# A change to a kernel

A Trainium2 kernel in raw Bass. Each change is traced through the code before it is run; then its result is given, and at the end why.

## The inputs

From the reference program:

~~~python
D_MODEL = 1024
BATCH = 1
SEQ = 256
DEPTH = 2
GRID_W = 64
CTX_LEN = 256
HEAD_DIM = 64
A_HEADS = 6
A_KV_HEADS = 2
A_GROUP = A_HEADS // A_KV_HEADS
WINDOW = 128
B_HEADS = 4
B_NOPE = 64
B_ROPE = 32
B_V = 64
B_Q_LORA = 256
B_KV_LORA = 128
C_HEADS = 6
C_KV_HEADS = 2
C_GROUP = C_HEADS // C_KV_HEADS
Q_BLOCK = 128
N_EXPERTS = 16
EXPERT_FF = 1024
CAPACITY_FACTOR = 2
N_BRANCHES = 3
ROPE_THETA = 10000.0
LN_EPS = 1e-5
RMS_EPS = 1e-6
ALPHA = (2 * DEPTH) ** 0.25
BETA = (8 * DEPTH) ** -0.25
A_SCALE = HEAD_DIM ** -0.5
B_SCALE = (B_NOPE + B_ROPE) ** -0.5
C_SCALE = HEAD_DIM ** -0.5
A_Q_W = A_HEADS * HEAD_DIM
A_KV_W = A_KV_HEADS * HEAD_DIM
C_Q_W = C_HEADS * HEAD_DIM
C_KV_W = C_KV_HEADS * HEAD_DIM
B_O_W = B_HEADS * B_V
IN_SIZES = (A_Q_W, A_KV_W, A_KV_W, B_Q_LORA, B_KV_LORA, B_ROPE, C_Q_W, C_KV_W, C_KV_W, N_BRANCHES * D_MODEL)
IN_W = sum(IN_SIZES)
BRANCH_W = A_Q_W + B_O_W + C_Q_W
kernel_name = "hybrid_diffusion_prefix_trunk"
def setup_inputs(seed: int = 0) -> dict:
    key = jax.random.key(seed)
    ks = jax.random.split(key, 24)
    nrm = lambda k, shape, scale: jax.random.normal(k, shape, jnp.float32) * scale
    gain = lambda k, shape: 1.0 + 0.02 * jax.random.normal(k, shape, jnp.float32)
    L = DEPTH
    return {
        "x": nrm(ks[0], (BATCH, SEQ, D_MODEL), 1.0),
        "c": nrm(ks[1], (BATCH, D_MODEL), 1.0),
        "ctx": nrm(ks[2], (BATCH, CTX_LEN, D_MODEL), 1.0),
        "c_ctx": nrm(ks[3], (D_MODEL,), 1.0),
        "w_ada": nrm(ks[4], (L, D_MODEL, 6 * D_MODEL), 0.5 * D_MODEL ** -0.5),
        "b_ada": nrm(ks[5], (L, 6 * D_MODEL), 0.01),
        "w_in": nrm(ks[6], (L, D_MODEL, IN_W), D_MODEL ** -0.5),
        "a_sink": nrm(ks[7], (L, A_HEADS), 0.5),
        "b_q_norm": gain(ks[8], (L, B_Q_LORA)),
        "b_kv_norm": gain(ks[9], (L, B_KV_LORA)),
        "b_w_uq": nrm(ks[10], (L, B_Q_LORA, B_HEADS * (B_NOPE + B_ROPE)), B_Q_LORA ** -0.5),
        "b_w_ukv": nrm(ks[11], (L, B_KV_LORA, B_HEADS * (B_NOPE + B_V)), B_KV_LORA ** -0.5),
        "c_q_norm": gain(ks[12], (L, HEAD_DIM)),
        "c_k_norm": gain(ks[13], (L, HEAD_DIM)),
        "w_branch": nrm(ks[14], (L, BRANCH_W, D_MODEL), A_Q_W ** -0.5),
        "w_out": nrm(ks[15], (L, D_MODEL, D_MODEL), BETA * D_MODEL ** -0.5),
        "ln1_g": gain(ks[16], (L, D_MODEL)),
        "ln1_b": nrm(ks[17], (L, D_MODEL), 0.01),
        "w_router": nrm(ks[18], (L, D_MODEL, N_EXPERTS), D_MODEL ** -0.5),
        "w_gate": nrm(ks[19], (L, N_EXPERTS, D_MODEL, EXPERT_FF), D_MODEL ** -0.5),
        "w_up": nrm(ks[20], (L, N_EXPERTS, D_MODEL, EXPERT_FF), D_MODEL ** -0.5),
        "w_down": nrm(ks[21], (L, N_EXPERTS, EXPERT_FF, D_MODEL), BETA * EXPERT_FF ** -0.5),
        "ln2_g": gain(ks[22], (L, D_MODEL)),
        "ln2_b": nrm(ks[23], (L, D_MODEL), 0.01),
    }
def setup_inputs(seed=0):
    import zlib
    import numpy as np
    out = dict(_drawn_inputs(seed))
    spreads = {}
    factors = {'ctx': 6.727,
     'c_ctx': 2.87,
     'b_ada': 8.0,
     'a_sink': 64.0,
     'b_q_norm': 8.0,
     'b_kv_norm': 8.0,
     'b_w_uq': 8.0,
     'b_w_ukv': 3.611,
     'c_q_norm': 8.0,
     'c_k_norm': 8.0,
     'ln1_b': 3.912,
     'ln2_b': 4.062}
    for name, (base, spread) in spreads.items():
        noise = np.random.default_rng([zlib.crc32(name.encode()), seed]).standard_normal(out[name].shape)
        drawn = base * np.exp(spread * noise) if base else spread * noise
        out[name] = __import__('jax').numpy.asarray(drawn.astype(out[name].dtype))
    for name, factor in factors.items():
        out[name] = (out[name] * factor).astype(out[name].dtype)
    return out
~~~

## The kernel

This version passes the check below. Parts that the changes do not touch are left out, as marked.

~~~python
import concourse.bass as bass
from concourse import mybir
from contextlib import ExitStack
F32 = mybir.dt.float32
F32R = mybir.dt.float32r
BF16 = mybir.dt.bfloat16
ALU = mybir.AluOpType
ACT = mybir.ActivationFunctionType
AX = mybir.AxisListType.X
P = 128
D = 1024
KT = D // P
# ... lines 13 to 16 left out
EXPERTS, CAP = 16, 32
# ... lines 18 to 20 left out
RING, SLOT = 10, 2048
KEPT = (8, 9)
# ... lines 23 to 44 left out
QKV_NEXT = [("P", 1, 0), ("N", 2), ("P", 1, 1), ("N", 3), ("P", 3, 0), ("N", 0), ("P", 3, 1), ("U", 0), ("N", 1),
            ("P", 2, 0), ("U", 1), ("TB", 0), ("U", 2), ("TB", 1)] + QKV_STEPS[18:]
QUERY_SPLITS = 8
# ... lines 48 to 54 stand in the diff
RAISE_AT = 7
SCATTER_AT = {8: 0, 10: 1, 13: 2, 16: 3}
SCATTERS = [4, 4, 4, 3, 1]
RESIDUAL_AT, ROWS_ONTO_AT = 14, {15: [12, 13], 16: [14]}
LAST_BANKS = (6, 7)
EXTRAS = [("A", 8192), ("A", 10240), ("B", 0), ("B", 2048), ("A", 2048), ("A", 4096), ("A", 6144), ("X", 0),
          ("hT", 0), ("hT", 2048)]
ABOVE, BELOW, EARLY_B, LATE_B, LOW, MID, HIGH, TOKENS, EARLY_H, LATE_H = range(RING, RING + len(EXTRAS))
AT_ONCE = {0: [ABOVE, BELOW, EARLY_B, LATE_B], 1: [ABOVE, BELOW, EARLY_B, LATE_B, *KEPT]}
AHEAD = {EARLY_B: ("down", 0, 0), LATE_B: ("down", 0, 1)}
UNTIL = {0: {EARLY_B: ("down", 0), LATE_B: ("down", 0), LOW: ("into", 3), MID: ("into", 7), HIGH: ("into", 7),
             EARLY_H: ("into", 3), LATE_H: ("into", 5)},
         1: {EARLY_B: ("down", 0), LATE_B: ("down", 0), LOW: ("into", 7), EARLY_H: ("into", 3), LATE_H: ("into", 5)}}
WEIGHT_AT = 3
FIRST_WIDTH = 512
FIRST_BANKS = (4, 5)
PAIRS = [("A", 0), ("A", 1), ("A", 2), ("B", 0), ("B", 2), ("C", 0), ("C", 1), ("C", 2)]
def head_at(j, h):
    br, first = PAIRS[j]
    return first + (h if br == "B" else 3 * h)
def trunk(nc, x, c, ctx_in, c_ctx, w_ada, b_ada, w_in, a_sink, b_q_norm, b_kv_norm, b_w_uq, b_w_ukv, c_q_norm,
          c_k_norm, w_branch, w_out, ln1_g, ln1_b, w_router, w_gate, w_up, w_down, ln2_g, ln2_b, consts, out):
    es = ExitStack()
    with es:
        def sb(name, shape):
            return es.enter_context(nc.sbuf_tensor(name, shape, F32))
        def sem(name):
            return es.enter_context(nc.semaphore(name))
# ... lines 83 to 92 left out
        X = fixed("X", [P, 4, D])
        hT = fixed("hT", [P, KT, 512])
        A = fixed("A", [P, 13312])
        B = fixed("B", [P, 4096])
# ... lines 97 to 99 left out
        h_hi = fixed("h_hi", [P, KT, 512], F32R, "ring", KEPT[0] * SLOT)
        query_hi = [fixed("query_hi_a", [P, 4, 512], F32R, "A"), fixed("query_hi_p", [P, 4, 512], F32R, "PR")]
        h_lo = fixed("h_lo", [P, KT, 512], F32R, "hT")
        o_hi = fixed("o_hi", [P, KT, 512], F32R, "A", 8192)
        o_lo = fixed("o_lo", [P, KT, 512], F32R, "B")
# ... lines 105 to 117 left out
        psum = es.enter_context(nc.psum_tensor("psum", [P, 8, 512], F32))
        mod_all = nc.dram_tensor("mod_all", (DEPTH, 2, 48, P), F32).ap()
        def part(t, at, *shape):
            n = 1
            for s in shape:
                n *= s
            v = t[:, at:at + n]
            if len(shape) == 2:
                v = v.rearrange("p (a b) -> p a b", b=shape[1])
            if len(shape) == 3:
                v = v.rearrange("p (a b c) -> p a b c", b=shape[1], c=shape[2])
            return v
# ... lines 130 to 136 left out
        iota1 = cst[:, C_IOTA:C_IOTA + CAP]
        qT = {"A": part(A, 0, 3, 512), "C": part(A, 3072, 3, 512), "B": part(A, 6144, 4, 512)}
# ... lines 139 to 144 stand in the diff
            return hi, h_lo[:, :, cols]
        def chosen(l, e):
            m = CAP * len(streams(l))
            return part(A, KT * 4 * m * (e // 4), KT, 4 * m)[:, :, e % 4 * m:(e % 4 + 1) * m]
        def chosen_rows(l, lo, hi, k, i):
            m = CAP * len(streams(l))
            groups = A[:, KT * m * lo:KT * m * hi].rearrange("p (g k e m) -> p g k e m", k=KT, e=4, m=m)
            return groups[:, :, k, :, CAP * i:CAP * i + CAP]
# ... lines 153 to 160 left out
        oT = part(B, 0, KT, 512)
# ... lines 162 to 167 left out
        bias_rows, cin = part(A, 0, P)[0:48 * DEPTH, :], part(A, 128, P)[0:2 * KT, :]
# ... lines 169 to 197 left out
        norm_par_in = sem("norm_par_in")
# ... lines 199 to 214 left out
        masks_ready = sem("masks_ready")
        max_ready = sem("max_ready")
# ... lines 217 to 222 stand in the diff
        aff_shifted = sem("aff_shifted")
        aff_exp = sem("aff_exp")
# ... lines 225 to 236 left out
        groups = {}
        fills, drains = [0] * 8, [0] * 8
        turn = [0]
        rotation = list(range(6))
# ... lines 241 to 247 left out
        def filled(eng, key):
            b, n, _ = groups[key]
            eng.wait_ge(bank_filled[b], n)
            return b
        def drained(eng, key):
            b, _, n = groups[key]
            eng.wait_ge(bank_drained[b], n)
        def second(eng, key):
            b, _, n = groups[key]
# ... lines 257 to 264 left out
        def tiles(l):
            return [t for s in streams(l) for t in (2 * s, 2 * s + 1)]
        def turn_in(l, kind, t):
            early = kind in ("H", "N") or kind in (("P", 1), ("P", 3))
            return EARLY_TILES[l].index(t) if early else t
        def first_tile(l):
            return sum(len(tiles(i)) for i in range(l))
# ... lines 272 to 274 left out
            return CAP * lo, w, 512 // (w * len(streams(l))) if part else 2
        def first_splits(l):
# ... lines 277 to 283 stand in the diff
            at = first_splits(l) + 15 + 2 * n
            return [at, at + 1]
        def split_order(l):
            f = first_splits(l)
            out = []
            for s in range(6):
                before = list(range(early_splits(l)[-1] + 1, f)) if s == 0 else []
# ... lines 291 to 294 left out
                else:
                    before += out_splits(l, 0)
                out.append((before, after))
            return out
        def units(l, s):
            return [(4 * n + 2 * q + h, j, h, q) for n, j in enumerate(PAIR_ORDER) for q in (0, 1) for h in (0, 1)]
# ... lines 301 to 314 left out
        def row_tiles(l):
            M = CAP * len(streams(l))
            return [(n, n * M + i * CAP, s) for n in range(P // M) for i, s in enumerate(streams(l))]
        @block.tensor
        def _(pe):
            def begin(key, takers=1, bank=None):
                b = rotation[turn[0] % len(rotation)] if bank is None else bank
                if bank is None:
                    turn[0] += 1
                if drains[b]:
                    pe.wait_ge(bank_drained[b], drains[b])
                fills[b] += 1
                drains[b] += takers
                groups[key] = (b, fills[b], drains[b])
                return b
# ... lines 330 to 362 left out
            def filled_event(key):
                b, n, _ = groups[key]
                return bank_filled[b], n
# ... lines 366 to 374 left out
            def may_hold(l, slot, what, e):
                name, last = UNTIL[l].get(slot, ("into", EXPERTS + 1))
                step = 2 * e if what != "down" else 2 * e + 3
                return step <= (2 * last if name == "into" else 2 * last + 3)
            def load_expert(l, after=None, slot=None, key=None):
                if key is None:
                    key = next(k for k in keys[l] if (l, k) not in loaded)
                what, e, kp = key
                if slot is None and waiting:
                    slot, after = waiting.pop(0)
                while slot is None:
# ... lines 386 to 394 left out
            def load_tokens(l):
                load_expert(l, filled_event(("hT", l, 1, 1)), TOKENS)
            def load_early(l):
# ... lines 398 to 404 stand in the diff
                waiting.extend([(LATE_H, filled_event(("R", l))), (EARLY_H, filled_event(("R", l)))])
            def close_slots():
# ... lines 407 to 421 left out
            def query_piece(src, i):
                n = load(src, 4, 512)
                m = take() if i is None else None
                lo = part(ring_r[:, slot_of[n], :], 0, 4, 512)
                hi = part(ring_r[:, slot_of[m], :], 0, 4, 512) if i is None else query_hi[i][:, :, :]
                splits[0].append((pieces[n], hi, lo, hi.bitcast(F32), (n, m)))
                return len(splits[0]), (n, m), hi, lo
            def split_rows(l, src, hi, lo, t):
                cols = slice(t * P, (t + 1) * P)
                splits[l].append((src[:, :, cols], hi[:, :, cols], lo[:, :, cols], hi[:, :, cols].bitcast(F32), None))
# ... lines 432 to 440 left out
            def mm3(o, a_hi, a_lo, b_hi, b_lo, first, last):
                mm(o, a_hi, b_hi, first, False)
                mm(o, a_hi, b_lo, False, False)
                return mm(o, a_lo, b_hi, False, last)
# ... lines 445 to 461 left out
            def first_products(q, kk):
                if kk == 0:
                    begin(("ada", 0, "first", q), bank=ADA_BANK)
                cols = slice(FIRST_WIDTH * q, FIRST_WIDTH * q + FIRST_WIDTH)
# ... lines 466 to 477 left out
            def first_turn(q):
                drained(pe, ("ada", 0, "first", q))
# ... lines 480 to 521 left out
            h_split, query_held = {}, {}
            def query_products(ch, t):
# ... lines 524 to 531 left out
                for i, (number, held, w_hi, w_lo) in enumerate(query_held[ch]):
                    pe.wait_ge(split_low, split_base(0) + number)
                    for k in range(4 * i, 4 * i + 4):
                        cols = slice(t * P, (t + 1) * P)
# ... lines 536 to 543 left out
            def qkv(l, steps):
                all_held = weights_held.setdefault(l, {})
                for step in steps:
# ... lines 547 to 552 left out
                    if kind == "H":
                        pe.wait_ge(x_ready, 2 * first_tile(l - 1) + len(tiles(l - 1)) + o + 1)
# ... lines 555 to 614 left out
            def attention(l, s, step):
                nk = 2 if s == 0 else 4
                us = units(l, s)
                for i in range(len(us) + 5):
                    if s == streams(l)[0] and i in LATE_TURNS:
                        qkv(l, LATE_TURNS[i])
                    for u, j, h, q in us[i:i + 2] if i % 2 == 0 else ():
                        br, first = PAIRS[j]
# ... lines 623 to 629 left out
                        if u % 4 == 0 and (j == 0 or PAIRS[j - 1][0] != br):
                            for tt in range(4):
                                drained(pe, (f"T{br}k" if br == "B" else f"T{br}r", l, tt))
# ... lines 633 to 653 left out
                    if i >= 5 and us[i - 5][0] % 4 == 3:
# ... lines 655 to 658 left out
                        br, h0 = PAIRS[j]
                        for k in range(nk):
                            for h in (0, 1):
                                col = HD * (h0 + h if br == "B" else h)
                                p = pT[:, (2 * (u // 4) + h) % 4, :].rearrange("p (k q) -> p k q", q=256)
                                ins = mm(psum[HD * h:HD * h + HD, b, 0:256], V[br][:, k, col:col + HD], p[:, k, :],
# ... lines 665 to 667 left out
            def gates(l):
                ts = tiles(l)
                base = split_base(l)
                o_split = {}
                ready = [0]
                def need(number):
                    if number > ready[0]:
                        ready[0] = number
                        pe.wait_ge(split_low, base + number)
                sets = [(n, br) for n in (0, 1) for br in range(3)]
                def gate_pieces(n, br):
                    at = GATE_COL + br * D + n * 512
                    return [split_piece(l, [w_in[l, 512 * h:512 * h + 512, at:at + 512]], 4, 512) for h in (0, 1)]
                def branch_rows(n, br):
                    lo, hi = (P * k for k in BRANCH_TILES[br])
                    m = w_branch[l, lo:hi, n * 512:n * 512 + 512]
                    if br == 1:
                        return [m]
                    return tuple((slice(HD * g, HD * g + HD), m[192 * g:192 * g + 192, :].rearrange("(k p) n -> p k n", p=HD))
# ... lines 687 to 700 stand in the diff
                    if (n, br) == (0, 0):
                        for t in ts:
                            o_split[t] = split_rows(l, oT, o_hi, o_lo, t)
                    banks = {}
                    for h in (0, 1):
                        number, m, w_hi, w_lo = wg[h]
                        for t in ts:
                            cols = slice(t * P, (t + 1) * P)
# ... lines 709 to 717 stand in the diff
                                event = end(ins, b)
                        if h == 0:
# ... lines 720 to 723 left out
                    number, m, w_hi, w_lo = wb
                    for t in ts:
# ... lines 726 to 733 stand in the diff
                    freed[m] = freed[m + 1] = event
                gates_done[l] = event
            def project_and_route(l):
                ts = tiles(l)
                last = len(ts) - 1
                R = EXPERTS * len(streams(l))
                base = split_base(l)
                wo = [[split_piece(l, [w_out[l, 512 * h:512 * h + 512, 512 * n:512 * n + 512]], 4, 512)
                       for h in (0, 1)] for n in (0, 1)]
                load_at_once(l)
                scores = begin(("R", l), bank=TURN_BANK)
                def turn(i):
                    pe.wait_ge(merged_ready, first_tile(l) + i + 1)
# ... lines 747 to 765 stand in the diff
                            freed[m] = freed[m + 1] = event
                        if n == 1:
                            projected[l] = event
                def turn_tokens(i):
                    if i == last or l:
                        throw_away(WARM_LAST if l and i == last else WARM_TURN)
                    pe.wait_ge(x_ready, 2 * first_tile(l) + i + 1)
                    x_transposes("h2T", l, ts[i])
                def score(i):
# ... lines 775 to 777 left out
                    if i == last or l:
                        throw_away(WARM_SCORE)
                    col = R * (t % 2) + EXPERTS * (t // 2 - streams(l)[0])
                    for k in range(KT):
                        if l and i == last - 1 and k == KT // 2:
                            throw_away(WARM_HALF)
                        if k % 4 == 0:
                            drained(pe, ("h2T", l, t, k // 4))
# ... lines 786 to 797 stand in the diff
                        turn_tokens(i - 1)
                    if i >= 2:
                        score(i - 2)
                open_slots(l)
                score(last - 1)
                turn_tokens(last)
                end(score(last), scores)
            def gather_rows(l, part, k0):
                lo, w, per = gather_cut(l, part)
                b = begin(("XS", l, part, k0))
# ... lines 808 to 815 left out
            def gather(l, part):
                for k0 in range(0, KT, gather_cut(l, part)[2]):
                    gather_rows(l, part, k0)
            def choose(l):
# ... lines 820 to 823 left out
                b = begin(("PT", l))
# ... lines 825 to 831 left out
                pe.wait_ge(onehot_ready, 2 * first_tile(l) + len(tiles(l)))
            def experts(l):
                M = CAP * len(streams(l))
                G = P // M
# ... lines 836 to 871 left out
                def rows_onto(e):
                    pe.wait_ge(y_ready, EXPERTS * l + e + 1)
                    last = e == EXPERTS - 1
# ... lines 875 to 897 left out
                def scatter_rows(g, j, ts, banks):
                    e, last = 4 * g + j, j == SCATTERS[g] - 1
# ... lines 900 to 937 left out
                for e in range(EXPERTS + 1):
# ... lines 939 to 942 left out
                    if e == 0:
                        pe.wait_ge(onehot_ready, 2 * (first_tile(l) + len(tiles(l))))
                    if e == min(TURN_AT):
                        pe.wait_ge(weighted_ready, first_tile(l) + len(tiles(l)))
# ... lines 947 to 1013 left out
        def _(sp):
            sp.dma_start(ident, consts[:, C_ID:C_ID + P]).then_inc(consts_in, 16)
            for dst, src, n, after in stream:
# ... lines 1017 to 1021 left out
                if not isinstance(src, (list, tuple)):
                    sp.dma_start(dst, src).then_inc(landed, 16)
                    continue
                if isinstance(src, tuple):
                    for where, rows in src:
                        sp.dma_start(dst[where], rows).then_inc(landed, 16)
                    continue
                if len(src) == 1:
                    sp.dma_start(dst, src[0].rearrange("(k p) n -> p k n", p=P)).then_inc(landed, 16)
# ... lines 1031 to 1042 left out
            for i, t in enumerate(tiles(DEPTH - 1)):
                sp.wait_ge(x_ready, 2 * first_tile(DEPTH) - len(tiles(DEPTH - 1)) + i + 1)
                sp.dma_start(out[0, i * P:(i + 1) * P, :], X[:, t, :]).then_inc(out_stored, 16)
            sp.wait_ge(out_stored, 16 * len(tiles(DEPTH - 1)))
        @block.gpsimd
        def _(pool):
# ... lines 1049 to 1059 left out
            def norm_par(l, second):
                g, b = ((ln2_g, ln2_b) if second else (ln1_g, ln1_b))
                pool.dma_start(norm_g, row(g[l, :])).then_inc(norm_par_in, 16)
                pool.dma_start(norm_b, row(b[l, :])).then_inc(norm_par_in, 16)
                if not second:
                    for s in (0, 1):
                        pool.dma_start(gate_of[s], row(mod_all[l, s, 8 * G1:8 * G1 + 8, :].rearrange("c p -> (c p)"))) \
                            .then_inc(norm_par_in, 16)
# ... lines 1068 to 1070 left out
                for n in range(D // w):
                    for s in streams(l):
                        cut = mod_all[l, s, 8 * G2:8 * G2 + 8, :].rearrange("c p -> (c p)")[n * w:(n + 1) * w]
                        pool.dma_start(gate_y[at:at + CAP, 0:w],
                                       cut.rearrange("(a n) -> a n", a=1).partition_broadcast(CAP)) \
                            .then_inc(norm_par_in, 16)
                        at += CAP
            for l in range(DEPTH):
# ... lines 1079 to 1096 left out
                pool.wait_ge(x_ready, 2 * first_tile(l) + len(tiles(l)))
                norm_par(l, True)
        @block.scalar
        def _(act):
            act.dma_start(cin[0:KT, :], c_ctx.rearrange("(k p) -> k p", p=P)).then_inc(c_in, 16)
            act.dma_start(cin[KT:2 * KT, :], c[0, :].rearrange("(k p) -> k p", p=P)).then_inc(c_in, 16)
# ... lines 1103 to 1115 left out
            def first_move(q):
                b = filled(act, ("ada", 0, "first", q))
                nc.scalar.copy(modrow[:, 256 * q:256 * q + 256], psum[:, b, 0:256]).then_inc(bank_drained[b], 1)
            def ada_move(l, third):
# ... lines 1120 to 1124 left out
                nc.scalar.copy(modrow, psum[:, b, :]).then_inc(bank_drained[b], 1)
            def ada_hook(step):
# ... lines 1127 to 1129 left out
                if "rows" in due:
# ... lines 1131 to 1138 left out
                    nc.scalar.copy(mod_rows[:, :], psum[0:96, b, 0:P]).then_inc(bank_drained[b], 1)
# ... lines 1140 to 1149 left out
            def qkv(l, steps, late=False):
                turns = 0
                for step in steps:
                    kind, t = step[0], step[-1]
                    cut = l == DEPTH - 1 and t < 2
                    cols = slice(t * P, (t + 1) * P)
# ... lines 1156 to 1166 left out
                    if kind == "P" and step[1] == 1:
# ... lines 1168 to 1170 left out
                        if cut:
                            run(nc.scalar.activation(sq[:, 0:128], psum[:, b, 384:512], ACT.Square,
                                                     accum_out=small[:, 1:2]))
                            nc.scalar.copy(V["A"][:, t, :], psum[:, b, 0:P]).then_inc(bank_drained[b], 1)
# ... lines 1175 to 1189 left out
                    if kind == "P" and step[1] == 3:
                        b = filled(act, ("P", l, 3, t))
                        nc.scalar.copy(V["C"][:, t, :], psum[:, b, 32:160]).then_inc(bank_drained[b], 1)
# ... lines 1193 to 1201 left out
                    if kind == "N":
                        b = filled(act, ("N", l, t))
                        first = 2 if cut else 0
# ... lines 1205 to 1221 left out
                    if kind in ("TA", "TC"):
                        if not cut:
# ... lines 1224 to 1226 left out
                            nc.scalar.copy(kT[kind[1]][:, cols], psum[:, b, 384:512]).then_inc(bank_drained[b], 1)
                        else:
                            b = filled(act, (kind + "r", l, t))
                            nc.scalar.copy(kT[kind[1]][:, cols], psum[:, b, 0:P]).then_inc(bank_drained[b], 1)
# ... lines 1231 to 1235 left out
            def attention(l, s, step):
                nk = 2 if s == 0 else 4
                us = units(l, s)
                for i in range(len(us) + 5):
                    if s == streams(l)[0] and i in TURNED_LATE:
                        qkv(l, TURNED_LATE[i])
                    if i < len(us):
                        u, j, h, q = us[i]
                        br, head = PAIRS[j][0], head_at(j, h)
# ... lines 1245 to 1249 left out
                        if br == "A":
# ... lines 1251 to 1258 left out
                    if 3 <= i < len(us) + 3:
# ... lines 1260 to 1265 left out
                        nc.scalar.copy(p[:, 0:nk, q * P:(q + 1) * P],
                                       psum[:, b, 0:nk * P].rearrange("p (k q) -> p k q", k=nk)) \
                            .then_inc(bank_drained[b], 1)
                    if i >= 5 and us[i - 5][0] % 4 == 3:
                        j = us[i - 5][1]
# ... lines 1271 to 1278 stand in the diff
                if where:
                    n, m = where
                    act.wait_ge(slot_filled[slot_of[n]], counts[n])
                    if m is not None and prior[m] is not None:
                        act.wait_ge(*freed[prior[m]])
                nc.scalar.copy(hi, src).then_inc(split_high, 1)
# ... lines 1285 to 1297 left out
            for l in range(DEPTH):
                n_gates = 6 * first_tile(l)
# ... lines 1300 to 1307 left out
                for (before, after), (n, br) in zip(split_order(l), [(n, br) for n in (0, 1) for br in range(3)]):
                    for i in before:
                        high(l, i)
                    for t in tiles(l):
                        b = filled(act, ("G", l, n, br, t))
# ... lines 1313 to 1316 left out
                        nc.scalar.activation(sg[:, i % 4, :], psum[:, b, :], ACT.Sigmoid) \
                            .then_inc(bank_drained[b], 1)
# ... lines 1319 to 1331 stand in the diff
                norm_root(2 * first_tile(l) + 1)
                for i, t in enumerate(ts):
                    between = l == DEPTH - 1 and i < len(ts) - 1
                    modulated("h2T", l, t, SC2, SH2, (0,) if between or i == len(ts) - 1 else (0, 1))
                    if i < len(ts) - 1:
                        norm_root(2 * first_tile(l) + i + 2)
# ... lines 1338 to 1342 left out
                M = CAP * len(streams(l))
                def gathered(part):
                    lo, w, per = gather_cut(l, part)
                    for k0 in range(0, KT, per):
                        b = filled(act, ("XS", l, part, k0))
                        at = 0
                        for k in range(k0, k0 + per):
                            for i, s in enumerate(streams(l)):
# ... lines 1351 to 1366 left out
                for e in range(EXPERTS):
# ... lines 1368 to 1378 left out
                    nc.scalar.copy(hidT[:, e % 2, 0:Wd], psum[:, b, 0:Wd]).then_inc(bank_drained[b], 1)
# ... lines 1380 to 1383 left out
        def _(dve):
# ... lines 1385 to 1390 left out
            def mark(sem):
                V_.engine_nop().then_inc(sem, 1)
            def first_columns(q):
# ... lines 1394 to 1396 left out
                for s in (0, 1):
                    dst = modcol[:, 0, s, 0:16].rearrange("p (c q g j) -> p c q g j", c=2, q=2, g=2)[:, :, q, :, :]
                    ins = V_.tensor_tensor(dst, src[:, :, :, :, s], bias, ALU.add)
                run(ins)
                mark(bank_drained[b])
# ... lines 1402 to 1404 left out
            def ada_columns(l, third):
# ... lines 1406 to 1408 left out
                dst = modcol[:, l, :, 16 * third:16 * third + 16]
# ... lines 1410 to 1413 left out
                mark(bank_drained[b])
# ... lines 1415 to 1459 left out
            def qkv(l, steps, late=False):
                turns = 0
                for step in steps:
# ... lines 1463 to 1472 left out
                    if kind == "P" and step[1] == 1:
# ... lines 1474 to 1479 left out
                        first = 1 if cut else 0
# ... lines 1481 to 1490 left out
                        mark(bank_drained[b])
                    if kind == "P" and step[1] == 3:
# ... lines 1493 to 1500 left out
                        else:
                            rope(t, psum[:, b, 0:ROPE_B], [(krr[:, t, :], lambda v: v[:, 0:ROPE_B])], 1, 8)
                            mark(bank_drained[b])
                    if kind == "U":
# ... lines 1505 to 1508 left out
                        if not cut:
# ... lines 1510 to 1513 left out
                            else:
# ... lines 1515 to 1518 left out
                                mark(bank_drained[b])
# ... lines 1520 to 1526 left out
                    if kind == "P" and step[1] == 0:
# ... lines 1528 to 1534 left out
                        mark(bank_drained[b])
                        mark(qk_ready)
                    if kind == "P" and step[1] == 2:
# ... lines 1538 to 1549 left out
                        mark(bank_drained[b])
# ... lines 1551 to 1574 left out
            def attention(l, s, step):
                nk = 2 if s == 0 else 4
                us = units(l, s)
                for i in range(len(us) + 5):
                    if s == streams(l)[0] and i in ROTATED_LATE:
                        qkv(l, ROTATED_LATE[i], late=True)
                    if i < len(us):
                        u, j, h, q = us[i]
                        br, head = PAIRS[j][0], head_at(j, h)
                        b = filled(dve, ("S", l, s, u))
                        c4 = 64 + 4 * (u % 4)
                        if br == "A":
# ... lines 1587 to 1596 left out
                    if 1 <= i < len(us) + 1:
# ... lines 1598 to 1600 left out
                        if PAIRS[j][0] == "A":
                            run(V_.tensor_tensor(small[:, c4 + 2:c4 + 3], small[:, c4 + 2:c4 + 3],
                                                 small[:, c4 + 1:c4 + 2], ALU.add))
# ... lines 1604 to 1609 stand in the diff
                    dve.wait_ge(std_ready, n)
                V_.bn_aggr(small[:, 41:43], stats[:, t, :, :].rearrange("p a b -> p (a b)")).then_inc(var_ready, 1)
                dve.wait_ge(std_ready, n + 1)
                run(V_.reciprocal(small[:, 46:47], small[:, 43:44]))
                run(V_.scalar_tensor_tensor(xt, xt, small[:, 41:42], norm_g, ALU.subtract, ALU.mult))
                run(V_.scalar_tensor_tensor(X[:, t, :], xt, small[:, 46:47], norm_b, ALU.mult, ALU.add))
                mark(x_ready)
            def low(l, i):
# ... lines 1618 to 1623 stand in the diff
                    b = second(dve, ("M", l, t, j))
                    V_.tensor_tensor(lo[:, 4 * j:4 * j + 4, :], psum[:, b, :].rearrange("p (k q) -> p k q", k=4),
                                     hi[:, 4 * j:4 * j + 4, :].bitcast(F32), ALU.subtract) \
                        .then_inc(bank_drained[b], 1)
            def residual(l, t, n):
                b = filled(dve, ("Y", l, t, n))
                half, xh = gated_y[:, n, :], X[:, t, 512 * n:512 * n + 512]
                V_.tensor_tensor(half, psum[:, b, :], gate_of[t // 2][:, 512 * n:512 * n + 512], ALU.mult) \
                    .then_inc(bank_drained[b], 1)
                drained(dve, ("Y", l, t, n))
                run(V_.scalar_tensor_tensor(xh, xh, ALPHA, half, ALU.mult, ALU.add))
                run(V_.bn_stats(stats[:, t, n, :], xh))
            def affinity(l):
# ... lines 1637 to 1643 left out
                V_.tensor_tensor(a, scores, peak.unsqueeze(3).to_broadcast([P, 2, n, EXPERTS]), ALU.subtract) \
                    .then_inc(aff_shifted, 1)
                mark(bank_drained[b])
# ... lines 1647 to 1649 left out
                run(V_.tensor_tensor(a, a, total.unsqueeze(3).to_broadcast([P, 2, n, EXPERTS]), ALU.mult))
            def route(l):
# ... lines 1652 to 1669 stand in the diff
                    layer_norm(l, t, 2 * first_tile(l) + i, X[:, t, :])
                modulated("h2T", l, tiles(l)[-1], SC2, SH2)
                affinity(l)
                mark(aff_ready)
# ... lines 1674 to 1676 left out
                mark(bank_drained[b])
# ... lines 1678 to 1685 left out
                mark(bank_drained[b])
                for lo, hi in (GATHERS[0], (GATHERS[0][1], EXPERTS)):
                    for t in tiles(l):
# ... lines 1689 to 1693 left out
            def weighted(l):
                S0 = streams(l)[0]
                dve.wait_ge(onehot_ready, 2 * (first_tile(l) + len(tiles(l))))
# ... lines 1697 to 1702 left out
            def experts(l):
                M = CAP * len(streams(l))
                Wd = D * M // P
                dve.wait_ge(norm_par_in, 160 * l + 160)
                G = P // M
# ... lines 1708 to 1750 left out
                for e in range(EXPERTS + 1):
                    if e < EXPERTS:
# ... lines 1753 to 1758 left out
                        mark(bank_drained[b])
                    if e == WEIGHT_AT:
                        weighted(l)
                    if e == RAISE_AT:
                        last = len(GATHERS) - 1
                        filled(dve, ("XS", l, last, KT - gather_cut(l, last)[2]))
                        for t in tiles(l):
# ... lines 1766 to 1768 left out
                    if e >= 1:
# ... lines 1770 to 1772 left out
                        mark(bank_drained[b])
# ... lines 1774 to 1783 left out
            for l in range(DEPTH):
# ... lines 1785 to 1788 left out
                    for n in range(QKV_TURNS - 3, QKV_TURNS):
                        ada_hook(n)
# ... lines 1791 to 1814 stand in the diff
                route(l)
                experts(l)
# ... lines 1817 to 1819 left out
def tables():
# ... lines 1821 to 1824 left out
    for q in (0, 1):
# ... lines 1826 to 1830 left out
        for half in (16, 8):
            freqs = (np.float32(10000.0) ** (-np.arange(half, dtype=np.float32) / half)).astype(np.float32)
            for axis, p in enumerate((pos // grid_w, pos % grid_w)):
                ang = p.astype(np.float32)[:, None] * freqs
                a = at + 2 * half * axis
                t[:, a:a + 2 * half] = np.concatenate([np.cos(ang), np.cos(ang)], 1)
                t[:, a + 4 * half:a + 6 * half] = np.concatenate([-np.sin(ang), np.sin(ang)], 1)
            at += 8 * half
# ... lines 1839 to 1857 left out
~~~

## The check

Each version is built for the chip and then run in the instruction-level simulator with its race detector on. The run must end, and the outputs must be finite and agree with the reference within bounds. A version can fail by a data race, a semaphore race, a deadlock, NaN or inf, wrong values, a read of memory that it has not written, or a refusal by the build. The simulator fills memory that was never written with NaN and refuses most reads of bytes that still belong to an earlier tile.

## Change 1, to the kernel above

~~~diff
--- before.py
+++ after.py
@@ -48,7 +48,8 @@
 QUERY_HIGH_AFTER = {(1, 0): [0], (1, 1): [1], (1, 2): [2], (1, 3): [3], (3, 1): [4], (3, 2): [5], (3, 3): [6], (2, 0): [7]}
 QUERY_LOW_AFTER = {(3, 0): [0], (3, 1): [1], (3, 2): [2], (3, 3): [3, 4, 5], (2, 0): [6], (2, 1): [7]}
 EARLY_SPLITS = 2
-EARLY_SPLITS_AT = (24, 28)
+EARLY_HIGH_AT = {0: (24, 28), 1: (10, 14, 24, 28)}
+EARLY_LOW_AT = {0: (), 1: (12, 16)}
 GATHERS = [(0, 4), (4, 8), (8, 16)]
 GATHER_AT = {3: 1, 7: 2}
 TURN_AT = {5: 0, 9: 1}
@@ -139,6 +140,7 @@
         kT = {"A": part(A, 8192, 512), "C": part(A, 8704, 512), "B": part(A, 9216, 4, 512)}
         V = {"A": part(A, 11264, 4, P), "C": part(A, 11776, 4, P), "B": part(A, 12288, 4, 256)}
         merged = part(A, 0, 4, D)
+        mixed = part(A, 0, KT, 512)
         def turned(l, t):
             cols = slice(t * P, (t + 1) * P)
             hi = narrow_hi[:, :, (t - 2) * P:(t - 1) * P] if l == DEPTH - 1 else h_hi[:, :, cols]
@@ -217,6 +219,9 @@
         prob_ready = sem("prob_ready")
         gate_used = sem("gate_used")
         merged_ready = sem("merged_ready")
+        mixed_ready = sem("mixed_ready")
+        mixed_high = sem("mixed_high")
+        mixed_low = sem("mixed_low")
         var_ready = sem("var_ready")
         std_ready = sem("std_ready")
         x_ready = sem("x_ready")
@@ -277,7 +282,7 @@
             return (QUERY_SPLITS if l == 0 else 0) + 2 * len(tiles(l)) + 3 - (len(tiles(l)) if l == 0 else 0)
         def early_splits(l):
             first = QUERY_SPLITS if l == 0 else 0
-            return list(range(first, first + EARLY_SPLITS))
+            return list(range(first, first + EARLY_SPLITS + (len(tiles(l)) if l else 0)))
         def split_base(l):
             return sum(first_splits(i) + 19 for i in range(l))
         def out_splits(l, n):
@@ -398,7 +403,7 @@
                 for slot in (MID, HIGH):
                     load_expert(l, filled_event(("O", l, 1, PAIR_ORDER[-1])), slot)
             def open_slots(l):
-                low = (LOW, filled_event(("M", l, tiles(l)[-1], 1)))
+                low = (LOW, filled_event(("M", l, tiles(l)[-1], 1)) if l else (mixed_low, KT))
                 waiting.extend([(ring_order[0], None), low] + [(s, None) for s in ring_order[1:]])
                 if l == 0:
                     waiting.extend([(s, projected[l]) for s in KEPT])
@@ -687,14 +692,12 @@
                                  for g in (0, 1))
                 for n, br in sets:
                     lo_k, hi_k = BRANCH_TILES[br]
-                    if (n, br) == (0, 0):
-                        wg = gate_pieces(n, br)
-                        if l:
-                            load_tokens(l)
-                        for t in ts if l else ():
+                    if l and (n, br) == (0, 0):
+                        for t in ts:
                             h_split[l, t] = split_rows(l, hT, h_hi, h_lo, t)
-                    else:
-                        wg = gate_pieces(n, br)
+                    wg = gate_pieces(n, br)
+                    if l and (n, br) == (0, 0):
+                        load_tokens(l)
                     if (n, br) == (0, 2):
                         load_early(l)
                     wb = split_piece(l, branch_rows(n, br), hi_k - lo_k, 512)
@@ -709,9 +712,13 @@
                             if h == 0:
                                 banks[t] = (begin(("G", l, n, br, t)), )
                             need(number)
-                            need(h_split[l, t])
+                            need(max(h_split[l, i] for i in ts) if l == 0 else h_split[l, t])
                             b = banks[t][0]
                             for k in range(4 * h, 4 * h + 4):
+                                if l == 0:
+                                    ins = mm3(psum[:, b, :], w_hi[:, k % 4, cols], w_lo[:, k % 4, cols], h_hi[:, k, :],
+                                              h_lo[:, k, :], k == 0, k == KT - 1)
+                                    continue
                                 ins = mm3(psum[:, b, :], h_hi[:, k, cols], h_lo[:, k, cols], w_hi[:, k % 4, :],
                                           w_lo[:, k % 4, :], k == 0, k == KT - 1)
                             if h == 1:
@@ -726,8 +733,12 @@
                         cols = slice(t * P, (t + 1) * P)
                         b = begin(("BR", l, n, br, t))
                         need(number)
-                        need(o_split[t])
+                        need(max(o_split.values()) if l == 0 else o_split[t])
                         for k in range(lo_k, hi_k):
+                            if l == 0:
+                                ins = mm3(psum[:, b, :], w_hi[:, k - lo_k, cols], w_lo[:, k - lo_k, cols], o_hi[:, k, :],
+                                          o_lo[:, k, :], k == lo_k, k == hi_k - 1)
+                                continue
                             ins = mm3(psum[:, b, :], o_hi[:, k, cols], o_lo[:, k, cols], w_hi[:, k - lo_k, :],
                                       w_lo[:, k - lo_k, :], k == lo_k, k == hi_k - 1)
                         event = end(ins, b)
@@ -747,19 +758,23 @@
                     for j in (0, 1):
                         transposes(("M", l, ts[i], j),
                                    [merged[:, ts[i], k * P:(k + 1) * P] for k in range(4 * j, 4 * j + 4)], takers=2)
-                def product(i, n):
+                def product(i, n, half=None):
                     t = ts[i]
-                    if n == 0:
+                    if n == 0 and l:
                         drained(pe, ("M", l, t, 0))
                         drained(pe, ("M", l, t, 1))
-                    if i == 0:
+                    if i == 0 and not half:
                         pe.wait_ge(split_low, base + wo[n][1][0])
-                    b = begin(("Y", l, t, n))
+                    b = groups["Y", l, t, n][0] if half else begin(("Y", l, t, n))
                     t_hi, t_lo = turned(l, t)
-                    for k in range(KT):
+                    for k in range(KT) if half is None else range(4 * half, 4 * half + 4):
+                        if half is not None and i == 0:
+                            pe.wait_ge(mixed_low, k + 1)
                         _, _, w_hi, w_lo = wo[n][k // 4]
                         ins = mm3(psum[:, b, :], t_hi[:, k, :], t_lo[:, k, :], w_hi[:, k % 4, :], w_lo[:, k % 4, :],
                                   k == 0, k == KT - 1)
+                    if half == 0:
+                        return
                     event = end(ins, b)
                     if i == last:
                         for _, m, _, _ in wo[n]:
@@ -786,12 +801,15 @@
                         ins = mm(psum[:, scores, col:col + EXPERTS], hT[:, k, t * P:(t + 1) * P], wr[:, k, :],
                                  k == 0, k == KT - 1)
                     return ins
-                turn(0)
-                turn(1)
-                for i in range(last + 1):
-                    product(i, 0)
-                    if i + 2 <= last:
-                        turn(i + 2)
+                if l == 0:
+                    for half in (0, 1):
+                        for i in range(last + 1):
+                            product(i, 0, half)
+                else:
+                    turn(0)
+                    turn(1)
+                    for i in range(last + 1):
+                        product(i, 0)
                 for i in range(last + 1):
                     product(i, 1)
                     if i >= 1:
@@ -1271,8 +1289,8 @@
                         b = filled(act, ("O", l, s, j))
                         nc.scalar.copy(oT[:, j, 256 * s:256 * s + 256], psum[:, b, 0:256]) \
                             .then_inc(bank_drained[b], 1)
-                    if s == 1 and i in EARLY_SPLITS_AT:
-                        high(l, early_splits(l)[EARLY_SPLITS_AT.index(i)])
+                    if s == 1 and i in EARLY_HIGH_AT[l]:
+                        high(l, early_splits(l)[EARLY_HIGH_AT[l].index(i)])
                 return step
             def high(l, i):
                 src, hi, _, _, where = splits[l][i]
@@ -1319,13 +1337,19 @@
                     for i in after:
                         high(l, i)
                 ts = tiles(l)
-                for i, t in enumerate(ts):
+                if l == 0:
+                    for k in range(KT):
+                        act.wait_ge(mixed_ready, k + 1)
+                        nc.scalar.copy(h_hi[:, k, :], mixed[:, k, :]).then_inc(mixed_high, 1)
+                    for o in out_splits(l, 1):
+                        high(l, o)
+                for i, t in enumerate(ts if l else ()):
                     for j in (0, 1):
                         b = filled(act, ("M", l, t, j))
                         nc.scalar.copy(turned(l, t)[0][:, 4 * j:4 * j + 4, :],
                                        psum[:, b, :].rearrange("p (k q) -> p k q", k=4)).then_inc(bank_drained[b], 1)
-                    if i in (1, len(ts) - 1):
-                        for o in out_splits(l, 1) if len(ts) == 2 else out_splits(l, 1)[i // 3:i // 3 + 1]:
+                    if i == len(ts) - 1:
+                        for o in out_splits(l, 1):
                             high(l, o)
                 act.wait_ge(mod_cols, 3 * (l + 1) + 1)
                 table_of(ACT.Sqrt, 58 + l)
@@ -1604,6 +1628,8 @@
                         run(V_.reciprocal(small[:, c4 + 2:c4 + 3], small[:, c4 + 2:c4 + 3]))
                         V_.tensor_scalar(prob[:, u % 4, 0:nk * P], prob[:, u % 4, 0:nk * P],
                                          small[:, c4 + 2:c4 + 3], None, ALU.mult).then_inc(prob_ready, 1)
+                    if s == 1 and i in EARLY_LOW_AT[l]:
+                        low(l, early_splits(l)[EARLY_LOW_AT[l].index(i)])
                 return step
             def layer_norm(l, t, n, xt):
                 if n:
@@ -1618,6 +1644,10 @@
                 src, _, lo, hi_read, _ = splits[l][i]
                 dve.wait_ge(split_high, split_base(l) + i + 1)
                 V_.tensor_tensor(lo, src, hi_read, ALU.subtract).then_inc(split_low, 1)
+            def mixed_rest(k):
+                dve.wait_ge(mixed_high, k + 1)
+                V_.tensor_tensor(h_lo[:, k, :], mixed[:, k, :], h_hi[:, k, :].bitcast(F32), ALU.subtract) \
+                    .then_inc(mixed_low, 1)
             def turned_low(l, t):
                 hi, lo = turned(l, t)
                 for j in (0, 1):
@@ -1652,18 +1682,14 @@
                 S0 = streams(l)[0]
                 R = EXPERTS * len(streams(l))
                 ts = tiles(l)
-                for i, t in enumerate(ts):
+                if l == 0:
+                    mixed_rest(KT - 1)
+                for t in ts if l else ():
                     turned_low(l, t)
-                    if i in (1, len(ts) - 1):
-                        for o in out_splits(l, 1) if len(ts) == 2 else out_splits(l, 1)[i // 3:i // 3 + 1]:
-                            low(l, o)
-                    if i >= 2:
-                        if i == 2:
-                            dve.wait_ge(norm_par_in, 160 * l + 64)
-                        residual(l, ts[i - 2], 0)
-                if len(ts) == 2:
-                    dve.wait_ge(norm_par_in, 160 * l + 64)
-                for t in ts[-2:]:
+                for o in out_splits(l, 1):
+                    low(l, o)
+                dve.wait_ge(norm_par_in, 160 * l + 64)
+                for t in ts:
                     residual(l, t, 0)
                 for i, t in enumerate(ts):
                     residual(l, t, 1)
@@ -1791,24 +1817,32 @@
                 for s in streams(l):
                     step = attention(l, s, step)
                 n_gates = 6 * first_tile(l)
-                for i in early_splits(l):
+                for i in early_splits(l)[len(EARLY_LOW_AT[l]):]:
                     low(l, i)
                 for (before, after), (n, br) in zip(split_order(l), [(n, br) for n in (0, 1) for br in range(3)]):
                     for i in before:
                         low(l, i)
+                    if l == 0 and (n, br) == (1, 2):
+                        filled(dve, ("G", l, n, br, 3))
+                        for k in range(KT // 2):
+                            mixed_rest(k)
                     for t in tiles(l):
                         b = filled(dve, ("BR", l, n, br, t))
                         drained(dve, ("G", l, n, br, t))
                         i = n_gates
                         n_gates += 1
-                        dst = merged[:, t, 512 * n:512 * n + 512]
+                        dst = merged[:, t, 512 * n:512 * n + 512] if l else mixed[:, 4 * n + t, :]
                         V_.tensor_tensor(dst if br == 0 else gtmp, sg[:, i % 4, :], psum[:, b, :], ALU.mult) \
                             .then_inc(gate_used, 1)
                         mark(bank_drained[b])
                         if br:
                             dve.wait_ge(gate_used, i + 1)
                             run(V_.tensor_tensor(dst, dst, gtmp, ALU.add))
-                            if br == 2 and n == 1:
+                            if br == 2 and l == 0:
+                                mark(mixed_ready)
+                                if n == 1 and t:
+                                    mixed_rest(4 * n + t - 1)
+                            if br == 2 and n == 1 and l:
                                 mark(merged_ready)
                     for i in after:
                         low(l, i)
~~~

### Trace

1. Hunks in order.
 - Constants: `EARLY_HIGH_AT`, `EARLY_LOW_AT` give split positions per layer.
 - `mixed = part(A, 0, KT, 512)`: a new view of A[0:4096].
 - Semaphores `mixed_ready`, `mixed_high`, `mixed_low`.
 - `early_splits`: layer 1 gains `len(tiles(l))` entries.
 - `open_slots`: layer 0's LOW load waits on `(mixed_low, KT)` instead of bank group M.
 - `gates`: h splits of layer 1 numbered before the gate pieces; layer 0's G and BR products swap operands.
 - `project_and_route`: `product` gets `half`; layer 0 no longer calls `turn`.
 - ScalarE: early highs by layer; layer 0 copies `mixed` into `h_hi`.
 - VectorE: early lows, `mixed_rest`, a new `route` order, a new gate destination, and a changed `mark(merged_ready)`.

2. Shapes in layer 0. The lhsT `w_hi[:, k % 4, cols]` is 128x128 and the rhs `h_hi[:, k, :]` is 128x512, so the output `psum[:, b, :]` is 128x512 fp32, one bank. For t = 0..3, `cols` covers the piece's 512 columns. `mixed[:, 4 * n + t, :]` therefore holds output channels 512n+128t onward over 512 tokens, which is the transposed layout that `merged` used to be turned into. `mixed` spans 4096 columns, as `merged` does; `o_hi` starts at A 8192, so the two are disjoint. The operand order of `mm3` keeps hi·hi, hi·lo, lo·hi.

3. Could a layer 0 G product run before all of h is split? `need(max(h_split[l, i] for i in ts) ...)` is at least each single value the old code waited for. Likewise `max(o_split.values())`: o splits are indices 11 to 14, done in the `before` list of s=0, range(10, 15). Nothing here waits on a later step.

4. Is `h_hi` overwritten while G still reads it? ScalarE runs `nc.scalar.copy(h_hi[:, k, :], mixed[:, k, :])` after its loop over all sets, so after `filled(act, ("G", l, 1, 2, 3))`. The Trainium skill, on TensorE, states that matmuls complete in program order, so all G reads are over. VectorE writes `h_lo` after `mixed_high` reaches k+1, which is later still.

5. Does VectorE at (1, 2) block the cycle? It waits for G(1,2,3), then `mixed_rest(0..3)`. Six banks rotate: G takes four, BR 0 and 1 the next two, BR 2 and 3 the banks of G 0 and 1, which ScalarE drains. Those products need no VectorE step beyond the earlier sets and the `before` lows. Then t=0 marks `mixed_ready` to 5, ScalarE copies k=4, t=1 marks 6 and calls `mixed_rest(4)`, and so on to `mixed_rest(6)`; `route` does `mixed_rest(KT - 1)`. The counts are 8 for each of the three semaphores. The contents of `after` at the last set are in left-out lines.

6. Layer 0 `product`. With half=0, i=0..3 begin four Y groups in four banks; half=1 reopens `groups["Y", l, t, n][0]` and ends them. `k == 0` starts and `k == KT - 1` stops each, and no group shares a bank. The waits `mixed_low` 1..4 and 5..8 are on i=0 and cover later i by queue order. `wo[0]` is waited at half=0 and `wo[1]` at n=1, i=0, the latter with lows issued in `route` before any residual. That closes.

7. LOW at A 2048 overlaps `mixed[:, 4:8, :]`. Its event `(mixed_low, KT)` comes after the last subtraction, and each subtraction follows the ScalarE copy of the same k. The load is ordered after both readers.

8. Layer 1 split numbering. h splits become 0 and 1, gate pieces 2 and 3, wb 4, o 5 and 6; `first_splits(1)` = 2·2+3 = 7. `early_splits(1)` is [0, 1, 2, 3], ScalarE positions 10, 14, 24, 28 (below 37 trips), VectorE lows 0 and 1 at 12 and 16, then 2 and 3 after attention. ScalarE at 10 is not held by VectorE at 12. `h_lo` is `hT`, so the lows overwrite `hT` during attention; whether `LATE_TURNS` still reads `hT` is in left-out lines, and is not guessed at.

9. The removed `turn` calls and `merged_ready`. Old VectorE code marked it once per tile at br == 2, n == 1, in both layers. Layer 0 has four tiles (`4 * n + t` and the literal t=3 of `filled(dve, ("G", l, n, br, 3))` agree), layer 1 has two, tiles 2 and 3. The old total was therefore 6. The new condition is `if br == 2 and n == 1 and l:`, so layer 0 adds 0 and layer 1 adds 2: the final value is 2.

10. Is the waiter adjusted? In `turn`, the unchanged line reads `pe.wait_ge(merged_ready, first_tile(l) + i + 1)`. `first_tile(l)` is `sum(len(tiles(i)) for i in range(l))`, so `first_tile(1)` = 4. In layer 1, `turn(0)` waits for 5 and `turn(1)` for 6. No hunk touches this line or `first_tile`, and layer 1 still takes the `else` branch with `turn(0)`, `turn(1)`.

11. Could another increment raise it? The only printed increments are `mark(merged_ready)` in this loop, and with them the old code met 1..4 and then 5, 6 exactly. No added line marks it. TensorE thus stops at `merged_ready >= 5` with the value at most 2.

12. What stands behind that wait? Layer 1's M groups are never filled, so ScalarE waits on `filled(act, ("M", l, t, j))` and VectorE, after its last gate set, in `turned_low` for those same banks. SP then waits for the layer 1 `x_ready`. Nothing can move TensorE on.

13. Remaining places. Layer 1's `route` and ScalarE tail keep their old order for two tiles. Layer 0's modulated writes of `hT` tile t follow `turn_tokens`, issued after `product(t, 1)`, whose reads of that tile are complete by then.

14. Weighing: the layer 0 rewrite traces through, and the overwriting of `hT` during layer 1's attention is only possible trouble. The `merged_ready` shortfall is certain on every schedule: a wait for 5 against a count that ends at 2. The forecast is a hang in layer 1's projection.

Verdict before the run: it deadlocks (chance of passing: 3 in 100).

### Result

The version deadlocked.

~~~text
DeadlockException: Deadlock detected!
simulate(): machine quiescent with 15 timeline(s) still parked — deadlock:
  Core 0: PE is stuck at I-5471 (EventSemaphore, just before kernel.py:521): merged_ready (Sem184) is 2 and must be >= 5. Everything found on this core that adds to it has run; DVE I-12737 (ISA, kernel.py:1416) is the last in program order.
  Core 0: ACT i
~~~

## Why change 1 failed

Another version passed the same check. Against the failing version:

~~~diff
--- before.py
+++ after.py
@@ -754,7 +754,7 @@
                 load_at_once(l)
                 scores = begin(("R", l), bank=TURN_BANK)
                 def turn(i):
-                    pe.wait_ge(merged_ready, first_tile(l) + i + 1)
+                    pe.wait_ge(merged_ready, i + 1)
                     for j in (0, 1):
                         transposes(("M", l, ts[i], j),
                                    [merged[:, ts[i], k * P:(k + 1) * P] for k in range(4 * j, 4 * j + 4)], takers=2)
~~~

The rule comes from the code and the message: a count that accumulates over layers must receive as many increments as its waits assume.

The change turned `if br == 2 and n == 1:` into `if br == 2 and n == 1 and l:` before `mark(merged_ready)`. Layer 0 has four tiles and now adds 0; layer 1 has two and adds 2, so the count ends at 2.

The failing `turn` still waits with `pe.wait_ge(merged_ready, first_tile(l) + i + 1)`. `first_tile(1)` is 4, so layer 1's `turn(0)` needs 5, which matches the message: "merged_ready (Sem184) is 2 and must be >= 5", with every increment on the core already run. PE stops before the layer 1 M transposes, and the engines that need those banks stop behind it.

The same wait was sound in the first kernel, because layer 0 added four there and the total reached 6.

The repair waits for `i + 1`. Only layer 1 calls `turn` now, so it waits for 1 and 2, one per tile as each is marked. That is a cure, not a silencing.

A chip would be harmed too (not run): the Trainium skill's page on debugging hangs lists an unsatisfiable set of semaphore waits as a cause of a kernel hang.

The trace in hindsight. The forecast was right, and by the real cause. Steps 9 and 10 decided it: 0 + 2 marks against a first wait of 4 + 0 + 1 = 5, the two numbers in the message. Step 11 is confirmed by the message, which says everything that adds to the semaphore has run.

Step 12 errs in one detail that does not touch the cause. SP reaches its `x_ready` waits only after its whole `stream` loop, and there layer 1's LOW load is given the event of the M group that is never filled, so SP most likely stops inside that loop. Steps 5 and 8 left points to left-out lines: the contents of `after`, and whether `LATE_TURNS` still reads `hT` during layer 1's attention. The passing version keeps that early `hT` overwrite, and its pass closes the doubt for the simulator's check only.

To carry over. When a change stops marking a running semaphore in one layer, recompute every wait on it in later layers, offsets such as `first_tile(l)` included, against the new total.
